# A change to a kernel

A Trainium2 kernel in Tile. Each change is traced through the code before it is run; then its result is given, and at the end why.

## The inputs

From the reference program:

~~~python
D_MODEL = 1024
BATCH = 1
SEQ = 512
DEPTH = 1
MLA_HEADS = 8
MLA_Q_RANK = 384
MLA_KV_RANK = 256
MLA_NOPE_DIM = 64
MLA_ROPE_DIM = 32
MLA_V_DIM = 64
MLA_QK_DIM = MLA_NOPE_DIM + MLA_ROPE_DIM
FOX_HEADS = 8
FOX_HEAD_DIM = 64
FOX_WIDTH = FOX_HEADS * FOX_HEAD_DIM
MIX_WIDTH = MLA_HEADS * MLA_V_DIM + FOX_WIDTH
ROPE_THETA = 10000.0
BLOCK_Q = 128
IN_SPLITS = (MLA_Q_RANK, MLA_KV_RANK, MLA_ROPE_DIM, FOX_WIDTH, FOX_WIDTH, FOX_WIDTH, FOX_HEADS)
IN_WIDTH = sum(IN_SPLITS)
PEER_HEADS = 8
N_KEYS = 128
N_EXPERTS = N_KEYS * N_KEYS
PEER_QDIM = 256
PEER_HALF = PEER_QDIM // 2
PEER_TOPK = 16
PEER_CHUNK = 64
EPS = 1e-6
kernel_name = "hybrid_mla_fox_peer_adaln_layer"
_drawn_inputs = setup_inputs
def setup_inputs(seed: int = 0) -> dict:
    key = jax.random.key(seed)
    ks = jax.random.split(key, 24)
    f32 = jnp.float32
    D = D_MODEL
    def nrm(k, shape, scale):
        return jax.random.normal(k, shape, f32) * scale
    def gain(k, n):
        return 1.0 + 0.02 * jax.random.normal(k, (n,), f32)
    x = jax.random.normal(ks[0], (BATCH, SEQ, D), f32)
    c = jax.random.normal(ks[1], (BATCH, D), f32)
    offset = jax.random.randint(ks[2], (BATCH, 1), 0, 1024, dtype=jnp.int32)
    positions = (offset + jnp.arange(SEQ, dtype=jnp.int32)[None, :]).astype(jnp.int32)
    return {
        "x": x,
        "c": c,
        "positions": positions,
        "w_ada": nrm(ks[3], (D, 6 * D), 0.5 * D ** -0.5),
        "b_ada": nrm(ks[4], (6 * D,), 0.01),
        "norm1_g": gain(ks[5], D),
        "w_in": nrm(ks[6], (D, IN_WIDTH), D ** -0.5),
        "mla_qa_g": gain(ks[7], MLA_Q_RANK),
        "mla_kva_g": gain(ks[8], MLA_KV_RANK),
        "w_uq": nrm(ks[9], (MLA_Q_RANK, MLA_HEADS * MLA_QK_DIM), MLA_Q_RANK ** -0.5),
        "w_ukv": nrm(ks[10], (MLA_KV_RANK, MLA_HEADS * (MLA_NOPE_DIM + MLA_V_DIM)), MLA_KV_RANK ** -0.5),
        "mla_q_g": gain(ks[11], MLA_QK_DIM),
        "mla_k_g": gain(ks[12], MLA_QK_DIM),
        "fox_q_g": gain(ks[13], FOX_HEAD_DIM),
        "fox_k_g": gain(ks[14], FOX_HEAD_DIM),
        "b_f": 2.0 + 0.5 * jax.random.normal(ks[15], (FOX_HEADS,), f32),
        "w_o": nrm(ks[16], (MIX_WIDTH, D), MIX_WIDTH ** -0.5),
        "norm2_g": gain(ks[17], D),
        "w_pq": nrm(ks[18], (D, PEER_HEADS * PEER_QDIM), D ** -0.5),
        "sub_keys": nrm(ks[19], (PEER_HEADS, 2, N_KEYS, PEER_HALF), PEER_HALF ** -0.5),
        "peer_u": nrm(ks[20], (N_EXPERTS, D), D ** -0.5),
        "peer_v": nrm(ks[21], (N_EXPERTS, D), PEER_HEADS ** -0.5),
    }
def setup_inputs(seed=0):
    import zlib
    import numpy as np
    out = dict(_drawn_inputs(seed))
    spreads = {}
    factors = {'b_ada': 5.929,
     'norm1_g': 8.0,
     'mla_qa_g': 8.0,
     'mla_kva_g': 8.0,
     'mla_q_g': 8.0,
     'mla_k_g': 8.0,
     'fox_q_g': 8.0,
     'fox_k_g': 8.0,
     'b_f': 4.512,
     'norm2_g': 6.703}
    for name, (base, spread) in spreads.items():
        noise = np.random.default_rng([zlib.crc32(name.encode()), seed]).standard_normal(out[name].shape)
        drawn = base * np.exp(spread * noise) if base else spread * noise
        out[name] = __import__('jax').numpy.asarray(drawn.astype(out[name].dtype))
    for name, factor in factors.items():
        out[name] = (out[name] * factor).astype(out[name].dtype)
    return out
~~~

## The kernel

This version passes the check below. Parts that the changes do not touch are left out, as marked.

~~~python
import math
from contextlib import ExitStack
import numpy as np
import concourse.bass as bass
import concourse.bacc as bacc
import concourse.tile as tile
from concourse import mybir
from concourse.bass_utils import run_bass_kernel_spmd
F32 = mybir.dt.float32
F32R = mybir.dt.float32r
F16 = mybir.dt.float16
I32 = mybir.dt.int32
U16 = mybir.dt.uint16
AF = mybir.ActivationFunctionType
OP = mybir.AluOpType
AX = mybir.AxisListType
PSUM = bass.MemoryType.PSUM
P = 128
S = 512
D = 1024
KD = D // P
NT = S // P
H = 8
QR, KVR, ND, RD, VD = 384, 256, 64, 32, 64
# ... lines 25 to 27 left out
NK = 128
TOPK = 16
NE = NK * NK
PAIRS = [(a, b) for a in range(TOPK) for b in range(TOPK) if (a + 1) * (b + 1) <= TOPK]
# ... lines 32 to 45 stand in the diff
        nb = TOPK // (a + 1)
        a2 = a
        while a2 < TOPK and TOPK // (a2 + 1) == nb:
            a2 += 1
        runs.append((col, a, a2 - a, nb))
        col += (a2 - a) * nb
        a = a2
    return runs
class Layer:
    def __init__(self, ctx, tc, I, out):
# ... lines 56 to 63 stand in the diff
        self.dr = pool("dr", 1, space=bass.MemoryType.DRAM)
    def bank(self, shape=(P, 512), name="bank"):
        return self.ps.tile(list(shape), F32, name=name, tag="bank")
    def k4(self, shape, name, dt=F32):
# ... lines 68 to 73 stand in the diff
        v = self.nc.vector
        nx, y, t = (self.sm([P, n], x + tag) for x in ("nx", "ry", "rt"))
        v.tensor_scalar(nx, ss, inv, EPS, op0=OP.mult, op1=OP.add)
# ... lines 77 to 82 left out
    def transposes(self, srcs, evac, rows=P):
        for j0 in range(0, len(srcs), 4):
            n = min(4, len(srcs) - j0)
            pb = self.bank()
            for j in range(n):
                self.nc.tensor.transpose(pb[:rows, j * P:(j + 1) * P], srcs[j0 + j], self.ident)
            evac(j0, n, pb[:rows, :n * P].rearrange("p (n t) -> p n t", n=n))
    def ecopy(self, dst, src, i=0):
# ... lines 91 to 97 left out
        def f(j, n, p):
            for q in range(n):
                d, s, x = dst[:, j + q, :], p[:, q, :], j + q
                if x % 2:
                    if b is None:
                        self.nc.vector.tensor_scalar(d, s, a[:, x:x + 1], None, op0=OP.mult)
                    else:
                        self.nc.vector.tensor_scalar(d, s, a[:, x:x + 1], b[:, x:x + 1], op0=OP.mult, op1=OP.add)
                else:
                    self.nc.scalar.activation(d, s, AF.Identity, scale=a[:, x:x + 1],
                                              bias=0.0 if b is None else b[:, x:x + 1])
        return f
    def mm(self, pb, lhs, rhs, kd):
        for k in range(kd):
            self.nc.tensor.matmul(pb, lhs(k), rhs(k), start=(k == 0), stop=(k == kd - 1))
    def setup(self):
        nc, cp, I = self.nc, self.cp, self.I
# ... lines 115 to 134 left out
        self.io16 = cp.tile([P, NK, OT], F16, name="io16")
# ... lines 136 to 153 left out
    def rope_tables(self):
        nc, cp, I = self.nc, self.cp, self.I
# ... lines 156 to 174 left out
        for _ in range(3):
# ... lines 176 to 183 left out
        for src, dst in ((r, sn), (rc, cs)):
            v.tensor_scalar(src, src, -top, top, op0=OP.max, op1=OP.min)
            nc.scalar.activation(dst, src, AF.Sin)
        sn, cs = (t.rearrange("p (a b) -> p a b", a=NT) for t in (sn, cs))
        self.rope = {}
        for j, name in enumerate("qk"):
            g1 = rg[:, j * RD:j * RD + hf][:, None, :].to_broadcast([P, NT, hf])
            g2 = rg[:, j * RD + hf:(j + 1) * RD][:, None, :].to_broadcast([P, NT, hf])
            c = cp.tile([P, NT, RD], F32, name="rc_" + name)
            s = cp.tile([P, NT, RD], F32, name="rs_" + name)
            v.tensor_tensor(out=c[:, :, :hf], in0=cs, in1=g1, op=OP.mult)
            v.tensor_tensor(out=c[:, :, hf:], in0=cs, in1=g2, op=OP.mult)
# ... lines 196 to 204 stand in the diff
        w = self.wload(self.I["w_ada"][j, half])
        acc = self.k3([P, 512], "macc")
        v.tensor_scalar(acc, w[:, 0], self.csb[:, 0:1], None, op0=OP.mult)
        for k in range(1, KD):
            v.scalar_tensor_tensor(out=acc, in0=w[:, k], scalar=self.csb[:, k:k + 1], in1=acc, op0=OP.mult, op1=OP.add)
        return acc
    def mod_cols(self, j, name, bias, gain=None):
        nc = self.nc
        t = self.cp.tile([P, KD], F32, name=name)
        pb = self.bank()
        for half in range(2):
            acc = self.mod_sums(j, half)
            for q in range(4):
                c = half * 4 + q
                nc.tensor.matmul(pb[:, c:c + 1], acc[:, q * P:(q + 1) * P], self.ones[:, 0:1], start=True, stop=True)
        nc.vector.tensor_tensor(out=t, in0=pb[:, :KD], in1=self.cols[:, bias * KD:(bias + 1) * KD], op=OP.add)
        if gain is not None:
            nc.vector.scalar_tensor_tensor(out=t, in0=t, scalar=1.0, in1=self.cols[:, gain * KD:(gain + 1) * KD],
                                           op0=OP.add, op1=OP.mult)
        return t
    def mod_row(self, j, name, row):
# ... lines 226 to 232 stand in the diff
            pb = self.bank()
            nc.tensor.matmul(pb, self.ones, acc, start=True, stop=True)
            nc.vector.tensor_tensor(out=t[:, c], in0=pb, in1=b[:, c], op=OP.add)
        return t
    def normed_T(self, dst, x, a, b):
        nc = self.nc
        h = self.k4([P, D], "xn")
        ss, rstd = self.sm([P, 1], "nss"), self.sm([P, 1], "nrs")
        nc.scalar.activation(h, x, AF.Square, accum_out=ss)
        self.rsqrt(rstd, ss, 1, 1.0 / D, "n")
        nc.vector.tensor_scalar(h, x, rstd, None, op0=OP.mult)
        self.transposes([h[:, k * P:(k + 1) * P] for k in range(KD)], self.scaled(dst, a, b))
    def latents(self, group, T):
# ... lines 246 to 257 stand in the diff
            nc.scalar.activation(cl[:, :QR], pq[:, :QR], AF.Square, accum_out=ss[:, 0:1], scale=QR ** -0.5)
            nc.scalar.activation(cl[:, QR:], pk[:, :KVR], AF.Square, accum_out=ss[:, 1:2], scale=KVR ** -0.5)
            nc.scalar.activation(cl[:, :RD], pk[:, KVR:KVR + RD], AF.Square, accum_out=ss[:, 2:3])
            self.rsqrt(rs, ss[:, :2], 2, 1.0, "l")
            v.tensor_scalar(cl[:, :QR], pq[:, :QR], rs[:, 0:1], None, op0=OP.mult)
            v.tensor_scalar(cl[:, QR:], pk[:, :KVR], rs[:, 1:2], None, op0=OP.mult)
            v.tensor_copy(kf, pk[:, KVR:n1])
# ... lines 265 to 270 stand in the diff
        z, e, s2, pl = (self.sm([P, H], x) for x in ("fz", "fe", "fs", "fp"))
        v.tensor_tensor(out=z, in0=T["fl"], in1=self.bf, op=OP.add)
# ... lines 273 to 284 left out
        pb = self.bank()
        for j in range(i + 1):
            nc.tensor.matmul(pb[:, :H], self.tri if j == i else self.ones, self.logf[j],
                             start=(j == 0), stop=(j == i))
        T["fcum"] = self.sm([P, H], "fcum", bufs=NT)
        v.tensor_copy(T["fcum"], pb[:, :H])
    def mla_qkv(self, group, T):
        I = self.I
# ... lines 293 to 298 stand in the diff
        lT = T["lT"]
        HQ = H // 2
        pq = [self.bank() for _ in range(2)]
        for a in range(2):
            self.mm(pq[a][:, :HQ * QK], lambda k: lT[:, k, :], lambda k: wuq[:, k, a * HQ * QK:(a + 1) * HQ * QK], 3)
        pk, pv = self.bank(), self.bank()
        self.mm(pk, lambda k: lT[:, 3 + k, :], lambda k: wkv[:, k, :H * ND], 2)
        self.mm(pv, lambda k: lT[:, 3 + k, :], lambda k: wkv[:, k, H * ND:], 2)
        T["V"] = self.k4([P, 2, H, VD], "V")
        nc.scalar.copy(T["V"][:, 0].rearrange("p h d -> p (h d)"), pv)
        k3 = pk.rearrange("p (h d) -> p h d", h=H)
        q3 = [p[:, :HQ * QK].rearrange("p (h d) -> p h d", h=HQ) for p in pq]
        ss, rs = self.sm([P, 2, H], "ssa"), self.sm([P, 2, H], "rsa")
        qa, ka = self.k3([P, H, QK], "qa"), self.k3([P, H, QK], "ka")
        for a in range(2):
            nc.scalar.activation(qa[:, a * HQ:(a + 1) * HQ], q3[a], AF.Square)
        nc.scalar.activation(ka[:, :, :ND], k3, AF.Square)
# ... lines 316 to 319 left out
        for a in range(2):
            hs = slice(a * HQ, (a + 1) * HQ)
# ... lines 322 to 324 left out
        bc = lambda t, n: t[:, None, :].to_broadcast([P, H, n])
# ... lines 326 to 343 left out
    def head_transposes(self, dst, src, rows, gain):
# ... lines 345 to 349 left out
        self.transposes([src[:, h, :] for h in range(H)], ev, rows)
    def fox_qkv(self, group, T):
        nc, I = self.nc, self.I
        v = nc.vector
        for j, n in enumerate(("w_fk", "w_fq")):
            w = self.wload(I[n])
            for i in group:
                pb = self.bank()
                self.mm(pb, lambda k: T[i]["hT"][:, k, :], lambda k: w[:, k, :], KD)
                p3 = pb.rearrange("p (h d) -> p h d", h=H)
                f = self.k3([P, H, FD + 2], "f")
                ss, rs = self.sm([P, H], "ssb"), self.sm([P, H], "rsb")
                nc.scalar.activation(f[:, :, :FD], p3, AF.Square)
                v.tensor_reduce(out=ss, in_=f[:, :, :FD], axis=AX.X, op=OP.add)
                self.rsqrt(rs, ss, H, 1.0 / FD, "h")
                v.tensor_tensor(out=f[:, :, :FD], in0=p3, in1=rs[:, :, None].to_broadcast([P, H, FD]), op=OP.mult)
                nc.gpsimd.memset(f[:, :, FD + j:FD + 1 + j], 1.0)
                nc.gpsimd.tensor_copy(f[:, :, FD + 1 - j], T[i]["fcum"])
# ... lines 368 to 378 stand in the diff
        n = (i + 1) * P
# ... lines 380 to 386 stand in the diff
            for j in range(i + 1):
                nc.tensor.matmul(ps[:, j * P:(j + 1) * P], T[i][Q][:, h, :], T[j][K][:, h, :], start=True, stop=True)
            s = self.k3([P, S], "s")
            v.tensor_tensor_reduce(out=s[:, :n], in0=ps[:, :n], in1=self.mask[:, S - n:], op0=OP.add, op1=OP.min,
                                   scale=1.0, scalar=3e38, accum_out=mn[:, h:h + 1])
# ... lines 392 to 411 stand in the diff
            for i in group:
                pb = self.bank()
                self.mm(pb, lambda k: T[i]["oT"][:, k, :], lambda k: w[:, k, :], KD)
# ... lines 415 to 426 stand in the diff
            ti = self.sm([P, len(group), 4, 2, TOPK], "ti", U16, bufs=4)
# ... lines 428 to 434 stand in the diff
                    self.mm(pb[:, :n], lambda k: w[:, k, j * P:(j + 1) * P], lambda k: hT[k // 4][:, k % 4, :], KD)
                    self.ecopy(qT[:, j, :], pb[:, :n], j)
                for a in range(len(group)):
                    pb = self.bank()
                    for j in range(4):
                        nc.tensor.matmul(pb[:, j * NK:(j + 1) * NK], qT[:, j, a * P:(a + 1) * P], keys[:, j, :],
                                         start=True, stop=True)
                    sc = self.k3([P, 4, NK], "sc")
                    nc.scalar.copy(sc.rearrange("p a b -> p (a b)"), pb)
                    for j in range(4):
# ... lines 445 to 459 stand in the diff
        self.normed_T(full, self.x[i], a2, b2)
        for q in range(2):
            nc.gpsimd.tensor_copy(hT[q][:, :, a * P:(a + 1) * P], full[:, q * 4:(q + 1) * 4, :])
        if i == SPARSE:
# ... lines 464 to 474 stand in the diff
        v.max_index(out=idx[:, :8], in_max=vals[:, :8], in_values=src)
        v.match_replace(out=scratch, in_to_replace=vals[:, :8], in_values=src, imm_value=-3e38)
        v.max(out=vals[:, 8:], in_=scratch)
        v.max_index(out=idx[:, 8:], in_max=vals[:, 8:], in_values=scratch)
    def select(self, tv, ti, ids, gate, hh, ng):
        nc = self.nc
        v = nc.vector
        R = ng * 4
        t1 = self.sm([P, R, 2, TOPK], "tif", bufs=1)
        v.tensor_copy(t1.rearrange("p r z k -> p (r z k)"), ti.rearrange("p a h z k -> p (a h z k)"))
        v.tensor_scalar(t1[:, :, 0, :], t1[:, :, 0, :], float(NK), None, op0=OP.mult)
        cand, cid = self.sm([P, R, NP], "cand", bufs=1), self.sm([P, R, NP], "cid", bufs=1)
        tv = tv.rearrange("p a h z k -> p (a h) z k")
        for col, a, na, nb in pair_runs():
            for src, dst in ((tv, cand), (t1, cid)):
                for q in range(1 if nb == 1 else na):
                    n = na if nb == 1 else nb
                    i0 = src[:, :, 0, a:a + n] if nb == 1 else src[:, :, 0, a + q:a + q + 1].to_broadcast([P, R, n])
                    i1 = src[:, :, 1, 0:1].to_broadcast([P, R, n]) if nb == 1 else src[:, :, 1, :n]
                    c0 = col + q * n
                    v.tensor_tensor(out=dst[:, :, c0:c0 + n], in0=i0, in1=i1, op=OP.add)
        ts, tp = self.sm([P, R, TOPK], "ts"), self.sm([P, R, TOPK], "tp", U16)
        tpf, idf = self.sm([P, R, TOPK], "tpf", bufs=1), self.sm([P, R, TOPK], "idf", bufs=1)
        c2 = self.sm([P, NP], "c2")
        for r in range(R):
            self.top16(cand[:, r], c2, ts[:, r], tp[:, r])
        v.tensor_copy(tpf, tp)
        for r in range(R):
# ... lines 503 to 508 stand in the diff
        v.tensor_tensor(out=tg, in0=ts, in1=ts[:, :, 0:1].to_broadcast([P, R, TOPK]), op=OP.subtract)
        nc.scalar.activation(tg, tg, AF.Exp)
        v.tensor_reduce(out=gs, in_=tg, axis=AX.X, op=OP.add)
        v.reciprocal(gs, gs)
        for a in range(ng):
            v.tensor_tensor(out=gate[:, a, 4 * hh:4 * hh + 4, :], in0=tg[:, 4 * a:4 * a + 4, :],
                            in1=gs[:, 4 * a:4 * a + 4][:, :, None].to_broadcast([P, 4, TOPK]), op=OP.mult)
    def gate_matrix(self, i, ids, gate):
        nc = self.nc
        v = nc.vector
        e = self.k3([P, 3, P], "e")
        ei = self.sm([P, 2, P], "ei", I32, bufs=1)
        v.tensor_scalar(ei[:, 0], ids, 7, None, op0=OP.logical_shift_right)
        v.tensor_scalar(ei[:, 1], ids, NK - 1, None, op0=OP.bitwise_and)
        v.tensor_copy(e[:, :2], ei)
        nc.scalar.activation(e[:, 2], gate, AF.Copy, scale=GSCALE)
        eT = self.k3([P, 3, P], "eT")
        pb = self.bank()
        for q in range(3):
            nc.tensor.transpose(pb[:, q * P:(q + 1) * P], e[:, q], self.ident)
        v.tensor_copy(eT.rearrange("p a b -> p (a b)"), pb[:, :3 * P])
        t0 = DENSE.index(i) * P
        e16 = self.sm([P, 4, P], "e16", F16, bufs=1)
        v.tensor_copy(e16[:, :3], eT[:, :3])
# ... lines 533 to 554 stand in the diff
        t = self.k4([P, D], "gat")
        self.nc.gpsimd.indirect_dma_start(out=t, out_offset=None, in_=self.I[table],
                                          in_offset=bass.IndirectOffsetOnAxis(ap=ids[:, k:k + 1], axis=0))
        return t
    def sparse_steps(self, ids, gate):
        nc = self.nc
        v = nc.vector
        n = H * TOPK
# ... lines 563 to 569 stand in the diff
                if b < n:
                    k = b + q
                    u = self.gather("peer_u", ids, k)
                    v.tensor_tensor_reduce(out=scr, in0=u, in1=h2, op0=OP.mult, op1=OP.add, scale=1.0, scalar=0.0,
                                           accum_out=a[:, k:k + 1])
                    yield
                if b:
                    k = b - TOPK + q
                    t = self.gather("peer_v", ids, k)
                    if k == 0:
                        v.tensor_scalar(self.y, t, w[:, 0:1], None, op0=OP.mult)
                    else:
                        v.scalar_tensor_tensor(out=self.y, in0=t, scalar=w[:, k:k + 1], in1=self.y,
                                               op0=OP.mult, op1=OP.add)
                    yield
            if b < n:
                s = slice(b, b + TOPK)
                nc.scalar.activation(w[:, s], a[:, s], AF.Gelu_apprx_tanh)
                v.tensor_tensor(out=w[:, s], in0=w[:, s], in1=gate[:, s], op=OP.mult)
    def split(self, src, name):
        nc = self.nc
        hi, lo = self.k4(src.shape, name + "hi", F32R), self.k4(src.shape, name + "lo", F32R)
        nc.scalar.copy(hi, src)
        nc.vector.tensor_tensor(out=lo, in0=src, in1=hi, op=OP.subtract)
        return hi, lo
# ... lines 595 to 600 stand in the diff
            if b:
                self.dense_v(b - 1, *st.pop(b - 1))
            for _ in range(2):
                next(sparse, None)
        for _ in sparse:
            pass
        return self.acc
# ... lines 608 to 625 stand in the diff
        if b % 2 == 0:
            self.ge2 = self.k3([P, 2, ND_T], "ge")
        ge = self.ge2[:, b % 2]
        nc.scalar.activation(ge, A, AF.Gelu_apprx_tanh)
        grp = lambda t: t.rearrange("p (g t) -> p g t", g=NG)
        nc.vector.tensor_tensor(out=grp(ge), in0=grp(ge), in1=self.gt[:, :, b % GI, :], op=OP.mult)
        whl = self.k3([P, 2, ND_T], "whl", F32R)
        wh, wl = whl[:, 0], whl[:, 1]
        nc.scalar.copy(wh, ge)
        nc.vector.tensor_tensor(out=wl, in0=ge, in1=wh, op=OP.subtract)
        return (wh, wl) + self.split(vt, "v")
    def dense_v(self, b, wh, wl, vh, vl):
        if self.acc is None:
            self.acc = [[self.bank(name="acc") for _ in range(2)] for _ in DENSE]
        for t in range(len(DENSE)):
            ts = slice(t * P, (t + 1) * P)
            for w, v in ((wh, vh), (wh, vl), (wl, vh)):
                for half in range(2):
                    self.nc.tensor.matmul(self.acc[t][half], w[:, ts], v[:, half * 512:(half + 1) * 512],
                                          start=(b == 0 and w is wh and v is vh), stop=(b == NK - 1 and w is wl))
    def finish(self, i, parts, g2):
        nc = self.nc
        y, x = self.k4([P, D], "fy"), self.k4([P, D], "fx")
        nc.sync.dma_start(x, self.xd[i])
        for half, p in enumerate(parts):
            cs = slice(half * 512, (half + 1) * 512)
            nc.vector.tensor_tensor(out=y[:, cs], in0=p, in1=g2[:, cs], op=OP.mult)
            nc.gpsimd.tensor_tensor(out=y[:, cs], in0=y[:, cs], in1=x[:, cs], op=OP.add)
# ... lines 654 to 695 stand in the diff
        for t, i in enumerate(DENSE):
            self.finish(i, acc[t], g2)
def layout(x, c, positions, w_ada, b_ada, norm1_g, w_in, mla_qa_g, mla_kva_g, w_uq, w_ukv, mla_q_g, mla_k_g,
           fox_q_g, fox_k_g, b_f, w_o, norm2_g, w_pq, sub_keys, peer_u, peer_v):
    A = np.ascontiguousarray
    a = lambda t: np.asarray(t)
    kp = lambda w: A(a(w).reshape(-1, P, w.shape[-1]).transpose(1, 0, 2))
    w_in = a(w_in)
    b = np.cumsum([0, QR, KVR, RD, H * FD, H * FD, H * FD, H])
    part = [w_in[:, b[j]:b[j + 1]] for j in range(7)]
    cols = lambda w, n: A(a(w).reshape(KD, P, -1, n).transpose(2, 1, 0, 3))
    kv = a(w_ukv).reshape(KVR, H, 2, ND).transpose(0, 2, 1, 3).reshape(KVR, 2 * H * ND)
    ba = a(b_ada).reshape(6, D)
    return {
        "x": A(a(x).reshape(S, D)),
        "c": A(a(c).reshape(KD, P).T),
        "pos": A(a(positions).astype(np.int32, copy=False).reshape(NT, P).T),
# ... lines 713 to 729 left out
def kernel(**inputs):
    arrays = layout(**inputs)
    nc = bacc.Bacc("TRN2", target_bir_lowering=False, num_devices=1)
    I = {n: nc.dram_tensor("in_" + n, v.shape, mybir.dt.from_np(v.dtype), kind="ExternalInput").ap()
# ... lines 734 to 739 left out
~~~

## The check

Each version is built for the chip and then run in the instruction-level simulator with its race detector on. The run must end, and the outputs must be finite and agree with the reference within bounds. A version can fail by a data race, a semaphore race, a deadlock, NaN or inf, wrong values, a read of memory that it has not written, or a refusal by the build. The simulator fills memory that was never written with NaN and refuses most reads of bytes that still belong to an earlier tile. Tile gives a tile its slot at its first write; tiles of one tag take their slots in the order in which the code first writes them, while other ready work may be reordered; a deadlock over slots is found when the kernel is built.

## Change 1, to the kernel above

~~~diff
--- before.py
+++ after.py
@@ -32,14 +32,13 @@
 NP = len(PAIRS)
 BIG = 1e30
 SPARSE = 3
-GROUPS = [[0, 1], [2, 3]]
 DENSE = [0, 1, 2]
 ND_T = len(DENSE) * P
 GT = 32
 NG = ND_T // GT
 GI = 8
 GSCALE = 4096.0
-OT = 16
+OT = 8
 def pair_runs():
     runs, col, a = [], 0, 0
     while a < TOPK:
@@ -56,8 +55,8 @@
         self.tc, self.nc, self.I, self.out = tc, tc.nc, I, out
         pool = lambda name, bufs=1, **k: ctx.enter_context(tc.tile_pool(name=name, bufs=bufs, **k))
         self.cp = pool("cp")
-        self.w16 = pool("w16", 2)
-        self.k4p = pool("k4", 28)
+        self.w16 = pool("w16", 3)
+        self.k4p = pool("k4", 23)
         self.k3p = pool("k3", 8)
         self.wk = pool("wk", 2)
         self.ps = pool("ps", 8, space=PSUM)
@@ -68,6 +67,8 @@
         return self.k4p.tile(list(shape), dt, name=name, tag="k4")
     def k3(self, shape, name, dt=F32):
         return self.k3p.tile(list(shape), dt, name=name, tag="k3")
+    def big(self, shape, name, dt=F32):
+        return self.w16.tile(list(shape), dt, name=name, tag="w")
     def sm(self, shape, name, dt=F32, bufs=None):
         return self.wk.tile(list(shape), dt, name=name, tag=name, **({"bufs": bufs} if bufs else {}))
     def rsqrt(self, out, ss, n, inv, tag):
@@ -196,9 +197,12 @@
             v.scalar_tensor_tensor(out=s[:, :, :hf], in0=sn, scalar=-1.0, in1=g2, op0=OP.mult, op1=OP.mult)
             v.tensor_tensor(out=s[:, :, hf:], in0=sn, in1=g1, op=OP.mult)
             self.rope[name] = (c, s)
+    def load(self, out, in_):
+        with self.tc.issue_after(self.last_load.ins):
+            self.nc.sync.dma_start(out, in_)
     def wload(self, src):
-        w = self.w16.tile(list(src.shape), F32, name="w", tag="w")
-        self.nc.sync.dma_start(w, src)
+        w = self.big(src.shape, "w")
+        self.last_load = self.nc.sync.dma_start(w, src)
         return w
     def mod_sums(self, j, half):
         v = self.nc.vector
@@ -226,7 +230,7 @@
         nc = self.nc
         t = self.k4([P, D], name)
         b = self.k4([P, D], name + "b")
-        nc.sync.dma_start(b, self.I["rows"][row:row + 1, :].to_broadcast([P, D]))
+        self.load(b, self.I["rows"][row:row + 1, :].to_broadcast([P, D]))
         for half in range(2):
             c = slice(half * 512, (half + 1) * 512)
             acc = self.mod_sums(j, half)
@@ -246,12 +250,17 @@
         nc, I = self.nc, self.I
         v = nc.vector
         n1 = KVR + RD + H
-        w0, w1 = self.wload(I["w_c0"]), self.wload(I["w_c1"])
+        pqs, pks = {}, {}
+        w0 = self.wload(I["w_c0"])
         for i in group:
-            hT = T[i]["hT"]
-            pq, pk = self.bank(), self.bank()
-            self.mm(pq[:, :QR], lambda k: hT[:, k, :], lambda k: w0[:, k, :], KD)
-            self.mm(pk[:, :n1], lambda k: hT[:, k, :], lambda k: w1[:, k, :], KD)
+            pqs[i] = self.bank()
+            self.mm(pqs[i][:, :QR], lambda k: T[i]["hT"][:, k, :], lambda k: w0[:, k, :], KD)
+        w1 = self.wload(I["w_c1"])
+        for i in group:
+            pks[i] = self.bank()
+            self.mm(pks[i][:, :n1], lambda k: T[i]["hT"][:, k, :], lambda k: w1[:, k, :], KD)
+        for i in group:
+            pq, pk = pqs[i], pks[i]
             cl = self.k3([P, QR + KVR], "cl")
             kf = self.sm([P, RD + H], "kf", bufs=NT)
             ss, rs = self.sm([P, 3], "ssl", bufs=NT), self.sm([P, 2], "rsl")
@@ -265,6 +274,7 @@
             lT = self.k3([P, 5, P], "lT")
             self.transposes([cl[:, k * P:(k + 1) * P] for k in range(5)], self.scaled(lT, self.latg))
             T[i].update(kpe=kf[:, :RD], fl=kf[:, RD:], sspe=ss[:, 2:3], lT=lT)
+            yield
     def forget(self, i, T):
         nc = self.nc
         v = nc.vector
@@ -293,6 +303,7 @@
         wuq, wkv = self.wload(I["w_uq"]), self.wload(I["w_ukv"])
         for i in group:
             self.mla_tile(i, T[i], wuq, wkv)
+            yield
     def mla_tile(self, i, T, wuq, wkv):
         nc = self.nc
         v, g = nc.vector, nc.gpsimd
@@ -368,11 +379,13 @@
                 name = ("Kb", "Qb")[j]
                 T[i][name] = self.k4([FD + 2, H, P], name)
                 self.head_transposes(T[i][name], f, FD + 2, self.qcol_b if j else None)
+                yield
         w = self.wload(I["w_fv"])
         for i in group:
             pb = self.bank()
             self.mm(pb, lambda k: T[i]["hT"][:, k, :], lambda k: w[:, k, :], KD)
             nc.scalar.copy(T[i]["V"][:, 1].rearrange("p h d -> p (h d)"), pb)
+            yield
     def attention(self, i, T, g):
         nc = self.nc
         v = nc.vector
@@ -380,7 +393,7 @@
         Q, K = (("Qa", "Ka"), ("Qb", "Kb"))[g]
         if "oT" not in T[i]:
             T[i]["oT"] = self.k4([P, KD, P], "oT")
-        po = self.bank()
+        po = [self.bank() for _ in range(2)]
         mn, sm = self.sm([P, H], "amn"), self.sm([P, H], "asm")
         for h in range(H):
             ps = self.bank()
@@ -392,20 +405,26 @@
             nc.scalar.activation(s[:, :n], s[:, :n], AF.Exp, scale=-1.0, bias=mn[:, h:h + 1], accum_out=sm[:, h:h + 1])
             pT = self.k3([P, NT, P], "pT")
             self.transposes([s[:, j * P:(j + 1) * P] for j in range(i + 1)], self.into(pT, h))
+            p0 = (h % 4) * 2 * VD
             for j in range(i + 1):
-                nc.tensor.matmul(po[:, h * VD:(h + 1) * VD], pT[:, j, :], T[j]["V"][:, g, h, :],
+                nc.tensor.matmul(po[h // 4][:, p0:p0 + 2 * VD], pT[:, j, :], T[j]["V"][:, g, h // 2 * 2:h // 2 * 2 + 2, :],
                                  start=(j == 0), stop=(j == i))
+            yield
         v.reciprocal(sm, sm)
         o = self.k3([P, H, VD], "o")
-        v.tensor_tensor(out=o, in0=po.rearrange("p (h d) -> p h d", h=H), in1=sm[:, :, None].to_broadcast([P, H, VD]),
-                        op=OP.mult)
+        for q in range(4):
+            hs = slice(2 * q, 2 * q + 2)
+            for z in range(2):
+                h = 2 * q + z
+                src = po[h // 4][:, (h % 4) * 2 * VD + z * VD:(h % 4) * 2 * VD + (z + 1) * VD]
+                v.tensor_scalar(o[:, h], src, sm[:, h:h + 1], None, op0=OP.mult)
         o = o.rearrange("p h d -> p (h d)")
         self.transposes([o[:, k * P:(k + 1) * P] for k in range(4)], self.into(T[i]["oT"][:, 4 * g:4 * g + 4, :], g))
     def out_proj(self, group, T, g1):
         nc = self.nc
         for i in group:
             self.x[i] = self.k4([P, D], "x1")
-            nc.sync.dma_start(self.x[i], self.I["x"][i * P:(i + 1) * P, :])
+            self.load(self.x[i], self.I["x"][i * P:(i + 1) * P, :])
         for half in range(2):
             w = self.wload(self.I["w_o"][half])
             cs = slice(half * 512, (half + 1) * 512)
@@ -415,12 +434,14 @@
                 t = self.k3([P, 512], "og")
                 nc.vector.tensor_tensor(out=t, in0=pb, in1=g1[:, cs], op=OP.mult)
                 nc.gpsimd.tensor_tensor(out=self.x[i][:, cs], in0=self.x[i][:, cs], in1=t, op=OP.add)
+                yield
     def scores(self, group, a2, b2):
         nc = self.nc
         n = len(group) * P
         hT = [self.k4([P, KD // 2, n], "h2T") for _ in range(2)]
         for a, i in enumerate(group):
             self.transposed_h2(i, a, hT, a2, b2)
+            yield
         R = []
         for hh in range(2):
             tv = self.sm([P, len(group), 4, 2, TOPK], "tv", bufs=4)
@@ -428,7 +449,7 @@
             for c in (2 * hh, 2 * hh + 1):
                 w = self.wload(self.I["w_pq"][c])
                 keys = self.k3([P, 4, NK], "keys")
-                nc.sync.dma_start(keys, self.I["keys"][c])
+                self.load(keys, self.I["keys"][c])
                 qT = self.k4([P, 4, n], "qpT")
                 for j in range(4):
                     pb = self.bank()
@@ -445,15 +466,17 @@
                         s2 = self.sm([P, NK], "sc2", bufs=1)
                         h, z = 2 * (c % 2) + j // 2, j % 2
                         self.top16(sc[:, j, :], s2, tv[:, a, h, z], ti[:, a, h, z])
+                    yield
             R.append((tv, ti))
-        return R
+        self.R[group[0]] = R
     def choose(self, group, R):
         ids, gate = (self.cp.tile([P, len(group), H, TOPK], dt, name=x + str(group[0]))
                      for x, dt in (("ids", I32), ("gate", F32)))
         for hh, (tv, ti) in enumerate(R):
-            self.select(tv, ti, ids, gate, hh, len(group))
+            yield from self.select(tv, ti, ids, gate, hh, len(group))
         f = lambda t, a: t[:, a].rearrange("p h k -> p (h k)")
-        return {i: (f(ids, a), f(gate, a)) for a, i in enumerate(group)}
+        for a, i in enumerate(group):
+            self.chosen[i] = f(ids, a), f(gate, a)
     def transposed_h2(self, i, a, hT, a2, b2):
         nc = self.nc
         full = self.k4([P, KD, P], "h2Tt")
@@ -464,11 +487,18 @@
             self.h2 = self.k4([P, KD, P], "h2")
             self.transposes([full[:, k, :] for k in range(KD)], self.into(self.h2))
         else:
+            nc.sync.dma_start(self.hd[i], full)
+    def dense_h2(self):
+        nc = self.nc
+        self.hhi, self.hlo = ([self.k4([P, 2, ND_T], x, F32R) for _ in range(4)] for x in ("hhi", "hlo"))
+        for i in DENSE:
+            h = self.k4([P, KD, P], "h2r")
+            nc.sync.dma_start(h, self.hd[i])
             t = DENSE.index(i) * P
             for q in range(4):
-                hi, lo = self.hhi[q][:, :, t:t + P], self.hlo[q][:, :, t:t + P]
-                nc.scalar.copy(hi, full[:, 2 * q:2 * q + 2, :])
-                nc.gpsimd.tensor_tensor(out=lo, in0=full[:, 2 * q:2 * q + 2, :], in1=hi, op=OP.subtract)
+                hi, lo, src = self.hhi[q][:, :, t:t + P], self.hlo[q][:, :, t:t + P], h[:, 2 * q:2 * q + 2]
+                nc.scalar.copy(hi, src)
+                nc.vector.tensor_tensor(out=lo, in0=src, in1=hi, op=OP.subtract)
     def top16(self, src, scratch, vals, idx):
         v = self.nc.vector
         v.max(out=vals[:, :8], in_=src)
@@ -503,6 +533,7 @@
             for k in range(TOPK):
                 v.scalar_tensor_tensor(out=c2, in0=self.io[:, :NP], scalar=tpf[:, r, k:k + 1], in1=cid[:, r],
                                        op0=OP.is_equal, op1=OP.mult, accum_out=idf[:, r, k:k + 1])
+            yield
         for a in range(ng):
             v.tensor_copy(ids[:, a, 4 * hh:4 * hh + 4, :], idf[:, 4 * a:4 * a + 4, :])
         gs, tg = self.sm([P, R], "gs"), self.sm([P, R, TOPK], "tg", bufs=1)
@@ -533,22 +564,23 @@
         v.tensor_tensor(out=e16[:, 3], in0=eT[:, 2], in1=e16[:, 2], op=OP.subtract)
         g16 = lambda t: t.rearrange("p (j t) -> p j t", t=OT)
         for c in range(P // GT):
-            st = self.w16.tile([P, NK, GT], F32, name="gst", tag="w")
+            st = self.big([P, NK, GT], "gst")
             for q in range(0, GT, OT):
-                o1, o2, hi, lo = (self.k4([P, NK, OT], x, F16) for x in ("o1", "o2", "ohi", "olo"))
+                o12, hl = (self.k4([P, 2, NK, OT], x, F16) for x in ("o12", "ohl"))
                 bc = lambda z: e16[:, z, c * GT + q:c * GT + q + OT][:, None, :].to_broadcast([P, NK, OT])
-                v.tensor_tensor(out=o1, in0=self.io16, in1=bc(0), op=OP.is_equal)
-                v.tensor_tensor(out=o2, in0=self.io16, in1=bc(1), op=OP.is_equal)
-                v.tensor_tensor(out=hi, in0=o1, in1=bc(2), op=OP.mult)
-                nc.gpsimd.tensor_tensor(out=lo, in0=o1, in1=bc(3), op=OP.mult)
+                v.tensor_tensor(out=o12[:, 0], in0=self.io16, in1=bc(0), op=OP.is_equal)
+                v.tensor_tensor(out=o12[:, 1], in0=self.io16, in1=bc(1), op=OP.is_equal)
+                v.tensor_tensor(out=hl[:, 0], in0=o12[:, 0], in1=bc(2), op=OP.mult)
+                nc.gpsimd.tensor_tensor(out=hl[:, 1], in0=o12[:, 0], in1=bc(3), op=OP.mult)
                 for t4 in range(0, OT, 4):
                     pb = self.bank()
                     for t in range(4):
-                        for z, o in enumerate((hi, lo)):
-                            nc.tensor.matmul(pb[:, t * P:(t + 1) * P], o2[:, :, t4 + t], o[:, :, t4 + t],
+                        for z in range(2):
+                            nc.tensor.matmul(pb[:, t * P:(t + 1) * P], o12[:, 1, :, t4 + t], hl[:, z, :, t4 + t],
                                              start=(z == 0), stop=(z == 1))
                     nc.scalar.activation(st[:, :, q + t4:q + t4 + 4].rearrange("p i t -> p t i"),
                                          pb.rearrange("p (t i) -> p t i", t=4), AF.Copy, scale=1.0 / GSCALE)
+                yield
             g = t0 // GT + c
             nc.sync.dma_start(self.G[:, g], st)
     def gather(self, table, ids, k):
@@ -563,7 +595,7 @@
         a = self.cp.tile([P, n], F32, name="sact")
         w = self.cp.tile([P, n], F32, name="swgt")
         self.y = self.k4([P, D], "y")
-        scr = self.k4([P, D], "scr")
+        scr = self.k3([P, D], "scr", mybir.dt.bfloat16)
         h2 = self.h2.rearrange("p k t -> p (k t)")
         for b in range(0, n + TOPK, TOPK):
             for q in range(TOPK):
@@ -595,6 +627,7 @@
     def dense(self, sparse):
         st = {}
         self.acc = None
+        self.dense_h2()
         for b in range(NK + 1):
             if b < NK:
                 st[b] = self.dense_u(b)
@@ -608,18 +641,17 @@
     def dense_u(self, b):
         nc, I = self.nc, self.I
         pe = nc.tensor
-        ut = self.k4([P, KD, P], "ut")
-        nc.sync.dma_start(ut, I["peer_uT"][b])
-        vt = self.k4([P, D], "vt")
-        nc.sync.dma_start(vt, I["peer_v"][b * P:(b + 1) * P, :])
+        ut, vt = self.k4([P, KD, P], "ut"), self.k4([P, D], "vt")
+        self.load(ut, I["peer_uT"][b])
+        self.load(vt, I["peer_v"][b * P:(b + 1) * P, :])
         if b % GI == 0:
-            self.gt = self.w16.tile([P, NG, GI, GT], F32, name="gt", tag="w")
+            self.gt = self.big([P, NG, GI, GT], "gt")
             nc.sync.dma_start(self.gt, self.G[:, :, b:b + GI, :])
         uh, ul = self.split(ut, "u")
         pa = self.bank()
         A = pa[:, :ND_T]
         for k in range(KD):
-            hh, hl = (x[k // 2][:, k % 2, :] for x in (self.hhi, self.hlo))
+            hh, hl = self.hhi[k // 2][:, k % 2, :], self.hlo[k // 2][:, k % 2, :]
             pe.matmul(A, uh[:, k, :], hh, start=(k == 0), stop=False)
             pe.matmul(A, uh[:, k, :], hl, start=False, stop=False)
             pe.matmul(A, ul[:, k, :], hh, start=False, stop=(k == KD - 1))
@@ -654,42 +686,58 @@
         nc.sync.dma_start(self.out[i * P:(i + 1) * P, :], y)
     def build(self):
         nc = self.nc
-        self.order = [i for g in GROUPS for i in g]
         self.setup()
         b1 = self.mod_cols(0, "b1", 0)
         a1 = self.mod_cols(1, "a1", 1, 4)
         T = [{} for _ in range(NT)]
-        self.hhi, self.hlo = ([self.k4([P, 2, ND_T], x, F32R) for _ in range(4)] for x in ("hhi", "hlo"))
+        self.hd = {i: self.dr.tile([P, KD, P], F32, name=f"hd{i}") for i in DENSE}
         self.G = self.dr.tile([P, NG, NK, GT], F32, name="G")
         self.xd = [self.dr.tile([P, D], F32, name=f"xd{i}") for i in range(NT)]
-        mods, R = None, []
-        for group in GROUPS:
+        self.R, self.chosen = {}, {}
+        mods = []
+        def base(group):
             for i in group:
                 T[i]["hT"] = self.k4([P, KD, P], "hT")
                 x = self.k4([P, D], "x")
-                nc.sync.dma_start(x, self.I["x"][i * P:(i + 1) * P, :])
+                self.load(x, self.I["x"][i * P:(i + 1) * P, :])
                 self.normed_T(T[i]["hT"], x, a1, b1)
-            self.latents(group, T)
-            self.mla_qkv(group, T)
+                yield
+            yield from self.latents(group, T)
+            yield from self.mla_qkv(group, T)
             for i in group:
                 self.forget(i, T[i])
-            self.fox_qkv(group, T)
+            yield from self.fox_qkv(group, T)
+        def mix(group):
             for i in group:
-                self.attention(i, T, 0)
-                self.attention(i, T, 1)
-            if mods is None:
-                mods = self.mod_row(2, "g1", 0), self.mod_cols(3, "b2", 2), self.mod_cols(4, "a2", 3, 5)
-            g1, b2, a2 = mods
-            self.out_proj(group, T, g1)
+                yield from self.attention(i, T, 0)
+                yield from self.attention(i, T, 1)
+            if not mods:
+                mods.extend((self.mod_row(2, "g1", 0), self.mod_cols(3, "b2", 2), self.mod_cols(4, "a2", 3, 5)))
+            yield from self.out_proj(group, T, mods[0])
             for i in group:
                 nc.sync.dma_start(self.xd[i], self.x[i])
-            R.append(self.scores(group, a2, b2))
-        for group, r in zip(GROUPS, R):
-            for i, s in self.choose(group, r).items():
-                if i == SPARSE:
-                    sparse = self.sparse_steps(*s)
-                else:
-                    self.gate_matrix(i, *s)
+            yield from self.scores(group, mods[2], mods[1])
+        def gates(group):
+            yield from self.choose(group, self.R[group[0]])
+            for i in group:
+                if i in DENSE:
+                    yield from self.gate_matrix(i, *self.chosen[i])
+        def weave(main, fill, n):
+            for _ in main:
+                for _ in range(n):
+                    next(fill, None)
+            for _ in fill:
+                pass
+        def chain(*gs):
+            for g in gs:
+                yield from g()
+        for _ in chain(lambda: base([0, 1]), lambda: mix([0, 1])):
+            pass
+        weave(chain(lambda: base([2, 3]), lambda: mix([2])), gates([0, 1]), 1)
+        weave(mix([3]), gates([2]), 1)
+        for _ in gates([3]):
+            pass
+        sparse = self.sparse_steps(*self.chosen[SPARSE])
         g2 = self.mod_row(5, "g2", 1)
         acc = self.dense(sparse)
         self.finish(SPARSE, [self.y[:, :512], self.y[:, 512:]], g2)
~~~

### Trace

1. Hunks in order.
 - Constants: `GROUPS` goes, `OT` 16→8.
 - Pools: tag `w` 2→3 slots, tag `k4` 28→23.
 - `big`: names tag `w` allocation.
 - `load`/`wload`: a NoSync edge behind `last_load`, on the sync queue.
 - `mod_row`: `b` goes through `load`.
 - `latents`: all `pqs` banks, then all `pks`, with yields.
 - `mla_qkv`, `fox_qkv`: yields.
 - `attention`: `po` becomes two banks, 128-column products, per-head evacuation.
 - `out_proj`, `scores`, `choose`, `select`: generators, results in `self.R` and `self.chosen`.
 - `transposed_h2`/`dense_h2`: dense h2 goes through DRAM `hd`; hi/lo are formed later, lo on VectorE.
 - `gate_matrix`: two packed F16 `k4` tiles replace four.
 - `scr`: bf16 in tag `k3`.
 - `dense_u`: `load` for `ut`, `vt`.
 - `build`: weaving of main and fill generators.

2. Space. Tag `w` holds 16 KiB slots (`[P, NK, GT]` fp32 = 16384 B), so +16 KiB. Tag `k4` loses 5 × 4 KiB = 20 KiB. `io16` goes from 4 KiB to 2 KiB. `o12` is 2·128·8·2 = 4096 B, exactly one `k4` slot. `scr` is 2048 B, below the 3072 B of `qa` in `k3`. The net is 6 KiB less; `ids`/`gate` total the same (two dense rows in "0", one each in "2" and "3").

3. Generators. Is any now-lazy body left unrun? `select` is called only by `yield from` in `choose`; `choose` and `gate_matrix` by `gates`; `latents`, `mla_qkv`, `fox_qkv` by `base`; `attention`, `out_proj`, `scores` by `mix`. `forget` has no yield and stays a plain call. `weave` drains `fill` after `main`. `self.R[2]` is stored by `mix([2])` inside the first weave, before `gates([2])` starts; `self.R[3]` before `gates([3])`. `mods` holds (g1, b2, a2) and the call passes `mods[2], mods[1]` to `(a2, b2)`: matched.

4. `self.order` is removed. No printed line reads it; the left-out lines cannot be judged.

5. Could the slots of `k4` deadlock? First writes within a tag follow code order, so the question is whether the live count in code order exceeds 23.
 - Scores of [0,1]: Ka, Kb, V twice = 6, g1 1, x1 2, h2T 2, full 1, xn 1 = 13.
 - End of fox for [2,3]: 6 + g1 + hT 2 + (V, Qa, Ka, Qb, Kb)·2 = 19. The first fill steps are still in `select`, which uses `wk` only.
 - Attention 2: 17 + oT = 18, plus `o12`, `ohl` in a fill step = 20.
 - Scores [2]: K/V 12, Q of tile 3 2, g1 1 = 15; x1, h2T 2, full, xn makes 20.
 - Attention 3: 15 + oT + 2 = 18.
 - Dense: hhi/hlo 8, g2, h2, y = 11; previous vh, vl 2; ut, vt, uh, ul 4; 17, and a gather makes 18.
 All are at most 20, with a margin for unseen temporaries in `mla_tile`.

6. Tag `w`, 3 slots. `latents` and `mla_qkv` hold at most 2, during steps 3 to 6 of the main. Fill `select` on [0,1] yields 8 rows × 2 = 16 times; main before attention yields 2+2+2+6 = 12. So `gst` first appears during attention of tile 2, where no weight is held. In `out_proj` and `scores` one weight and one `gst` are live: 2. In the second weave, 2 × 4 = 8 select yields precede `gst`, again inside attention. The count closes at or below 3.

7. Does `issue_after` close a cycle? The first `load` comes in `base([0, 1])`, after `mod_cols` has called `wload`, so `last_load` exists. Each edge points to an earlier line, as do slot releases, so code order remains a feasible schedule. A load queued behind a `wload` that awaits a slot waits only on earlier code.

8. Other tags. `tv`/`ti` have 4 slots: R[0] holds 2, `scores([2])` takes 2; `gates([0,1])` is drained before `scores([3])` takes R[0]'s. `tif`, `cand`, `cid`, `tpf`, `idf`, `e16` have one slot each, all but `tif` and `cand` held across yields, but only one fill generator runs and main never names them. `sc2` and `c2` are different tags. In `k3`, main holds `lT` twice or `keys`, `scr` holds one in dense next to `ge`, `whl`: below 8.

9. PSUM. `latents` holds 4 banks plus 1 for a transpose. Attention holds `po` 2, `ps` 1, a transpose 1, and fill steps keep none across a yield. Dense keeps 6 `acc` + `pa`, as before. All are within 8.

10. Attention numbers. h=5, g=0: bank 1, `p0` = 128, V heads 4 and 5. Evacuation has q=2, z=1: bank 1, columns 1·128+64 to 256, which is head 5. h=0: columns 0:64; h=7: 448:512. Bank width 4·128 = 512. Does `start` of head h+1 harm head h? The Trainium skill's PSUM page says the first matmul clears written bits over the bank, not data; head h has finished its j loop by then, and matmuls complete in program order. Each head overwrites its own 128 columns and reads only values written by its group. `V[:, g]` is fully written in both halves before use. The moving operand is `[P,2,64]` against an output `[P,128]`: 128 contiguous elements both ways; no printed rule refuses the shape difference, though a builder check on it would be unseen.

11. `hd`. `full` is written by `normed_T`, sent to `hd[i]` for i=0,1,2; `dense_h2` reads after all three. It is a DRAM tile of the pool, like `xd`, so the write and read are tracked. Tile 3 takes the `h2` branch. `lo` as F32R on VectorE matches `split`. The q slices 2q:2q+2 cover KD=8, and `hhi[k // 2][:, k % 2]` reads the same layout.

12. `gate_matrix`. q = 0,8,16,24, each with t4 = 0,4, fills 32 columns of `st`; `bc` is `[P,128,8]`, like `io16`. GpSimd reads and writes SBUF only. Strided F16 stationary and moving operands were already used, now with step 8. g runs over 0..11 = NG, all written before `gt` is read.

13. `scr` as bf16: is that a low-precision accumulation? The sum goes to `accum_out=a[:, k:k + 1]`, fp32, and `scr` is never read. The Trainium skill's VectorE page gives fp32 internal compute. Even rounded products would shift a 1024-term dot only slightly. A builder check that looked at `out` would be the remaining danger; none is printed.

14. Weighing. No tag exceeds its slots, each moved read has an earlier writer, and numbers are preserved. The riskiest new access is the woven reuse of slots with `k4` at 23; the peak of 20 closes it. Residual doubt lies in the 3-D moving operand, bf16 `scr`, and unseen uses of `self.order`. The forecast is that the version passes.

Verdict before the run: it passes the check (chance of passing: 80 in 100).

### Result

The version passed the check.

## Why change 1 passed

A near version deadlocked:

~~~text
DeadlockException: Deadlock detected!
Tile Kb_2620 (needed by I-2626, InstTensorCopy from kernel.py::348) is waiting for a slot of tag 'k4' of pool 'k4' (bufs=23); all of that tag's slots are held by Ka_2388, Ka_2487, Ka_488, Ka_571, Kb_684, Kb_729, Qa_2389, Qa_2488, V_2345, V_2444, V_445, V_528, g1_1306, hT_1994, hT_2122, hhi_216, hhi_217, hhi_218, hhi_219, hlo_220, hlo_221, hlo_222, hlo_223.
Tile ei_4014 (needed by I-4015, InstTensorScalarPtr from kernel.py::535) is waiting for a slot of tag 'ei' (without tag= or offset=, a tile's tag is its name) of pool 'wk' (bufs=1); all of that tag's slots are held by ei_3127.
[cut]
~~~

From that version to this one (the hunks that bear on the fault; 11 others are left out):

~~~diff
--- before.py
+++ after.py
@@ -478,9 +488,16 @@
             self.transposes([full[:, k, :] for k in range(KD)], self.into(self.h2))
         else:
+            nc.sync.dma_start(self.hd[i], full)
+    def dense_h2(self):
+        nc = self.nc
+        self.hhi, self.hlo = ([self.k4([P, 2, ND_T], x, F32R) for _ in range(4)] for x in ("hhi", "hlo"))
+        for i in DENSE:
+            h = self.k4([P, KD, P], "h2r")
+            nc.sync.dma_start(h, self.hd[i])
             t = DENSE.index(i) * P
             for q in range(4):
-                hi, lo = self.hhi[q][:, :, t:t + P], self.hlo[q][:, :, t:t + P]
-                nc.scalar.copy(hi, full[:, 2 * q:2 * q + 2, :])
-                nc.gpsimd.tensor_tensor(out=lo, in0=full[:, 2 * q:2 * q + 2, :], in1=hi, op=OP.subtract)
+                hi, lo, src = self.hhi[q][:, :, t:t + P], self.hlo[q][:, :, t:t + P], h[:, 2 * q:2 * q + 2]
+                nc.scalar.copy(hi, src)
+                nc.vector.tensor_tensor(out=lo, in0=src, in1=hi, op=OP.subtract)
     def top16(self, src, scratch, vals, idx):
         v = self.nc.vector
@@ -611,4 +628,5 @@
         st = {}
         self.acc = None
+        self.dense_h2()
         for b in range(NK + 1):
             if b < NK:
@@ -674,5 +691,5 @@
         a1 = self.mod_cols(1, "a1", 1, 4)
         T = [{} for _ in range(NT)]
-        self.hhi, self.hlo = ([self.k4([P, 2, ND_T], x, F32R) for _ in range(4)] for x in ("hhi", "hlo"))
+        self.hd = {i: self.dr.tile([P, KD, P], F32, name=f"hd{i}") for i in DENSE}
         self.G = self.dr.tile([P, NG, NK, GT], F32, name="G")
         self.xd = [self.dr.tile([P, D], F32, name=f"xd{i}") for i in range(NT)]
~~~

The place where the near version failed is tag `k4` at 23 slots. At the end of `base([2, 3])` the live tiles are Ka, Kb and V for tiles 0 and 1 (6), g1 (1), hT (2), and V, Qa, Ka, Qb, Kb for tiles 2 and 3 (10), which makes 19. Attention with the woven `o12` and `ohl` makes 20.

What keeps this under 23 is that `self.hhi, self.hlo` are now created in `dense_h2`, called at the start of `dense`. Until then the dense tiles wait in DRAM through `nc.sync.dma_start(self.hd[i], full)`.

The near version created the eight tiles in `build`, before the first group, and they live until the dense loop ends. Its message lists Ka 4, Kb 2, Qa 2, V 4, g1 1, hT 2, hhi 4 and hlo 4, which is 23. `Kb_2620` found no slot, and every other holder is still needed by later attention or projection work. Without the eight, the same point holds 15. The old demand of 19 + 8 = 27 fitted the earlier 28 slots. The wait on `ei_4014` is likely a consequence, since the single `ei` slot belongs to gate work further along.

The rule comes from the message and the stated slot behaviour: when all of its tag's slots are held, a tile waits until a holder of its tag is released.

On a chip. No chip run of this version is shown, and a pass in the simulator leaves that open.

The trace in hindsight. Step 5 decided it: its 19 at the end of fox equals the 15 holders other than hhi and hlo in the near message, plus the two Kb and two Qb of tiles 2 and 3 still to come. It did not say that early hhi and hlo would make 27, though it counted them only in the dense phase, where they now belong, and step 11 traced the `hd` path.

The pass settles for this check the 3-D moving operand of step 10, the bf16 `scr` of step 13 and the removed `self.order` of step 4. Step 4 rested on left-out lines, and so did the margin in step 5 for unseen temporaries in `mla_tile`. The remaining counts in steps 2, 6, 8, 9 and 12 recompute to the same values.

To carry over. When a change cuts a tag's slots and interleaves phases, count live tiles at the widest point in code order, including tiles first written early and read only in a late phase. Here, parking that data in DRAM and forming those tiles in the late phase removed eight from the peak.
